# A change to a kernel

A Trainium2 kernel in raw Bass. Each change is traced through the code before it is run; then its result is given, and at the end why.

## The inputs

From the reference program:

~~~python
D_MODEL = 1024
BATCH = 1
SEQ = 1024
DEPTH = 1
CONV_WIDTH = D_MODEL
CONV_K = 3
N_Q_HEADS = 16
N_KV_HEADS = 4
HEAD_DIM = 64
ATTN_WIDTH = N_Q_HEADS * HEAD_DIM
KV_WIDTH = N_KV_HEADS * HEAD_DIM
WINDOW = 128
BLOCK = 128
N_BRANCHES = 2
EPS = 1e-6
NEG_INF = -1e30
IN_SIZES = (CONV_WIDTH, CONV_WIDTH, CONV_WIDTH, CONV_WIDTH,
            ATTN_WIDTH, KV_WIDTH, KV_WIDTH, ATTN_WIDTH,
            N_BRANCHES * D_MODEL)
IN_COLS = sum(IN_SIZES)
SPLIT_POINTS = tuple(int(c) for c in np.cumsum(IN_SIZES)[:-1])
N_MEM = 256
MIX_WIDTH = D_MODEL
POOL_WIDTH = MIX_WIDTH // 2
POOL_GROUPS = 4
POOL_GROUP_DIM = POOL_WIDTH // POOL_GROUPS
POOL_WINDOWS = (2, 4, 8, 16)
GLA_VALUE_WIDTH = MIX_WIDTH - POOL_WIDTH
GLA_KEY_WIDTH = GLA_VALUE_WIDTH // 2
GLA_HEADS = 4
GLA_DK = GLA_KEY_WIDTH // GLA_HEADS
GLA_DV = GLA_VALUE_WIDTH // GLA_HEADS
GLA_GATE_RANK = 16
GLA_GATE_NORMALIZER = 16.0
GLA_CHUNK = 64
OFF_Q = POOL_WIDTH
OFF_K = OFF_Q + GLA_KEY_WIDTH
XATTN_HEADS = 4
def setup_inputs(seed=0):
    out = dict(first_inputs(seed))
    for name, value in second_inputs(seed + 1).items():
        if name != "x":
            out[name + "_2"] = value
    return out
def setup_inputs(seed=0):
    import zlib
    import numpy as np
    out = dict(_drawn_inputs(seed))
    spreads = {}
    factors = {'q_norm_g': 8.0,
     'k_norm_g': 8.0,
     'sinks': 25.643,
     'gate_b': 8.0,
     'gk_b_2': 3.309,
     'gla_norm_w_2': 3.01,
     'norm_xattn_w_2': 8.0,
     'norm_mem_w_2': 7.201,
     'ffn_conv_b_2': 46.766,
     'norm_ffn_w_2': 8.0}
    for name, (base, spread) in spreads.items():
        noise = np.random.default_rng([zlib.crc32(name.encode()), seed]).standard_normal(out[name].shape)
        drawn = base * np.exp(spread * noise) if base else spread * noise
        out[name] = __import__('jax').numpy.asarray(drawn.astype(out[name].dtype))
    for name, factor in factors.items():
        out[name] = (out[name] * factor).astype(out[name].dtype)
    return out
~~~

## The kernel

This version passes the check below. Parts that the changes do not touch are left out, as marked.

~~~python
from contextlib import ExitStack
from itertools import accumulate
import concourse.bass as bass
from concourse import mybir
F32 = mybir.dt.float32
F32R = mybir.dt.float32r
U32 = mybir.dt.uint32
ALU = mybir.AluOpType
ACT = mybir.ActivationFunctionType
AX_X = mybir.AxisListType.X
P = 128
D = 1024
S = 1024
KT = D // P
HALF = 512
# ... lines 16 to 19 left out
HEADS, KV, DH = 16, 4, 64
MEM = 256
POOL_WINDOWS = (2, 4, 8, 16)
CHUNK = 64
XHEADS, XD = 4, 256
FF = 2816
FF_TILES = FF // P
# ... lines 27 to 44 left out
T_X = T_F + FILLERS
C_PLAIN = 2
# ... lines 47 to 54 stand in the diff
T_V = T_QK + 4
T_R = T_V + 4
# ... lines 57 to 69 left out
T_FF = T_XO + 8
PLAIN = 3
T_DN = T_FF + 2 * PLAIN
T_LAST = T_DN + 16
FORM_PAIRS = FF_TILES - PLAIN
WEIGHT_ORDER = ("a11", "s1", "a12", "s2", "s3", "a22", "s4")
# ... lines 76 to 84 left out
FFW = ROWS0
# ... lines 86 to 96 left out
    def link(self, ins):
        self.add(ins)
        self.eng.wait_ge(self.sem, self.value())
# ... lines 100 to 106 left out
def hybrid_then_mixer_kernel(nc, x, norm_g, w_in, conv_w, q_norm_g, k_norm_g, sinks, w_conv_out, w_attn_out,
# ... lines 108 to 112 left out
    with ctx:
        def sem(name):
            return ctx.enter_context(nc.semaphore(name))
        BIG = KT * S * 4
# ... lines 117 to 120 left out
        A, B, C, DD, E = (base0 + n * BIG for n in range(5))
        WRING = base0 + 5 * BIG
        def at(name, shape, dtype, offset):
            size = 4
            for n in shape[1:]:
                size *= n
            assert offset + size <= end0, (name, offset + size - end0)
            return nc.alloc_sbuf_tensor_at(name, shape, dtype, offset=offset)
        wbytes = KT * P * 4
        wraw = [at(f"wraw{n}", [P, KT, P], F32, WRING + n * wbytes) for n in range(2)]
        whi = [at(f"whi{n}", [P, KT, P], F32R, WRING + (2 + n) * wbytes) for n in range(2)]
        wlo = [at(f"wlo{n}", [P, KT, P], F32R, WRING + (4 + n) * wbytes) for n in range(2)]
# ... lines 133 to 140 left out
        R = keep("R", [P, S], F32)
# ... lines 142 to 149 left out
        hgb = keep("hgb", [P, 16], F32)
# ... lines 151 to 169 left out
        TMP = top[0]
# ... lines 171 to 204 left out
        C0, C1 = T_X % 2, 1 - T_X % 2
        CHK = KT // 2
# ... lines 207 to 220 left out
        cu2 = at("conv_u", [P, 2, S + 2], F32, TMP)
        cvb = at("c_form_v", [P, HALF], F32, late - 1536)
        tv = at("conv_result", [P, S], F32, E + 28672)
        zg = at("o_gate", [P, S], F32, TMP + 8224)
# ... lines 225 to 239 stand in the diff
        qk32 = at("qk32", [P, 4, S], F32, A)
        gv32 = at("gv32", [P, 4, S], F32, A + BIG // 2)
        r32 = at("r32", [P, 4, S], F32, B)
        pool32 = at("pool32", [P, 4, S], F32, B + BIG // 2)
# ... lines 244 to 287 left out
        HK = KT // 2
# ... lines 289 to 321 left out
        bank = [ctx.enter_context(nc.psum_tensor(f"bank{n}", [P, 2, HALF], F32)) for n in range(4)]
        def fill_bank(m):
            return (m - 2 * FILLERS) % 3
        def ps(n):
            return bank[n // 2][:, n % 2, :]
# ... lines 327 to 331 left out
        s_w = [sem(f"weights_loaded{n}") for n in range(2)]
        s_whi = sem("weights_hi")
        s_wlo = sem("weights_lo")
        s_acc = sem("acc_ready")
        s_free = sem("acc_free")
# ... lines 337 to 343 left out
        s_back = sem("x_back")
# ... lines 345 to 388 left out
        s_gt = sem("gate_tanh")
        s_conv_stored = sem("conv_stored")
        s_conv_back = [sem(f"conv_and_others_back{n}") for n in range(8)]
        s_chi = sem("conv_hi")
        s_clo = sem("conv_lo")
        s_mg = sem("merged_ready")
        s_mhi = sem("merged_hi")
        s_mlo = sem("merged_lo")
# ... lines 397 to 449 left out
        s_braw = sem("form_sums")
        s_bu = sem("form_terms")
        s_as = sem("weight_sums")
        s_ahi = sem("weight_forms_hi")
        s_alo = sem("weight_forms_lo")
        s_m = sem("form_products")
        s_cp = sem("form_copies")
        s_c = sem("form_results")
# ... lines 458 to 475 left out
        spill = nc.dram_tensor("x_spill", [P, KT * S], F32).ap()
        spill_v = spill.rearrange("p (k s) -> p k s", k=KT)
        conv_spill = nc.dram_tensor("conv_spill", [P, KT * S], F32).ap().rearrange("p (k s) -> p k s", k=KT)
        SPILLED = FILLERS + 2 * len(EXTRA_PAIRS)
        spilled_at = {c: n for n, c in enumerate(FILL_TILES + [c for pair in EXTRA_PAIRS for c in pair])}
        fill_spill = nc.dram_tensor("filler_spill", [P, SPILLED * S], F32).ap()\
            .rearrange("p (t s) -> p t s", t=SPILLED)
        o_spill = nc.dram_tensor("o_spill", [D, S], F32).ap()
        o_parts = o_spill.rearrange("(g d n) s -> g d n s", g=2, d=DH)
        FILLED, XR, OB, ZB, OS = s_conv_back[0:4], *s_conv_back[4:8]
        RING = 16 * FILLERS // 4
# ... lines 487 to 492 stand in the diff
        f_spill = nc.dram_tensor("ffn_spill", [P, FF_TILES * S], F32).ap().rearrange("p (t s) -> p t s", t=FF_TILES)
# ... lines 494 to 501 stand in the diff
            k0, h = {"b11": (0, 0), "b21": (HK, 0), "b22": (HK, 1), "t4": (0, 1)}[name]
# ... lines 503 to 527 left out
        def _(sp):
            def load(t, slot, src):
                if not isinstance(t, int) or t >= 2:
                    sp.wait_ge(s_wlo, t - 1)
                k = src.shape[1]
                sp.dma_start(wraw[slot][:, 0:k, :], src).then_inc(s_w[slot], 16)
            def loads(t0, n, *srcs):
                m = len(srcs)
                with sp.Fori(0, n // m) as i:
                    for j, (w, c, step) in enumerate(srcs):
                        load(m * i + (t0 + j), (t0 + j) % 2, w[:, :, bass.ds(i * step + c, 1), :]
                             .rearrange("p k t n -> p k (t n)"))
# ... lines 540 to 559 left out
            def load_conv(p, n):
# ... lines 561 to 565 left out
                sp.dma_start(wraw[slot][:, :, :], w1[:, :, c, :]).then_inc(s_w[slot], 16)
            sp.wait_ge(s_wlo, T_YB - 1)
            load_conv(0, 0)
            sp.wait_ge(s_wlo, T_YB)
            load_conv(0, 1)
            wa, wc = tiles(w_attn_out[0]), tiles(w_conv_out[0])
            for p in range(C_PAIRS):
                sp.wait_ge(s_as, 4 * p + 4)
                sp.wait_ge(s_alo, 7 * p + 3)
# ... lines 575 to 578 left out
                sp.wait_ge(s_alo, 7 * p + 6)
                if p < C_LAST:
                    load_conv(p + 1, 1)
                else:
# ... lines 583 to 591 stand in the diff
            w2v = tiles(win2[:, 8 * P:12 * P])
            w2g = tiles(win2[:, 12 * P:13 * P])
            w2r = tiles(win2[:, 12 * P + 16:16 * P + 16])
            loads(T_P, 4, (w2p, 0, 2), (w2p, 1, 2))
# ... lines 596 to 602 left out
            for j in range(len(X_TILES) + KT):
                t = T_XQ + j
                if j < len(X_TILES):
                    kind, n = X_TILES[j]
                    if kind == "o":
                        h, half = VO[n]
                        wo_h = xattn_wo_2[0][h * XD:(h + 1) * XD, half * HALF:(half + 1) * HALF]
                        if t >= 2:
                            sp.wait_ge(s_wlo, t - 1)
# ... lines 612 to 623 left out
            def load_gate(p):
                sp.dma_start(wraw[G0][:, :, :], gate_of(p + PLAIN)).then_inc(s_w[G0], 16)
# ... lines 626 to 695 left out
        def _(pool):
# ... lines 697 to 747 left out
            def load_x_again(n):
                cols = (slice(0, HALF), slice(HALF, 7 * P), slice(7 * P, S))[n]
                pool.wait_ge(OS, 32 * (4, 7, 8)[n])
                pool.wait_ge(XR if n else s_spill, 16 * n if n else 16 * KT)
                pool.dma_start(xr[:, :, cols], spill_v[:, :, cols]).then_inc(XR, 16)
# ... lines 753 to 766 left out
            def load_z(n):
                if n:
                    pool.wait_ge(s_og, n)
                pool.dma_start(zg[:, :], fill_spill[:, spilled_at[Z_A + n], :]).then_inc(ZB, 16)
            def store_conv(b):
# ... lines 772 to 781 stand in the diff
                    .then_inc(FILLED[e], 16)
            pool.wait_ge(s_braw, 16)
# ... lines 784 to 800 left out
                pool.wait_ge(FILLED[e], RING + 16)
# ... lines 802 to 811 stand in the diff
            built.link(pool.memset(cmask[0:CHUNK, CHUNK:P], 0.0))
# ... lines 813 to 823 stand in the diff
            pool.dma_start(pw[:, :, :], pool_w_2[0].rearrange("g c d -> c g d")).then_inc(s_pw_loaded, 16)
# ... lines 825 to 847 left out
        def _(pe):
            def each(sem, base):
                return lambda k, h: None if h else (sem, base + k + 1)
            def dense(t, slot, hi, lo, k_tiles=KT, ready=None, free=None):
                pe.wait_ge(s_wlo, t + 1)
                for h in range(2):
                    pe.wait_ge(s_free, 2 * t + (h - 3 if free is None else free[h]))
                    acc = ps(2 * slot + h)
                    for k in range(k_tiles):
                        if ready is not None and ready(k, h) is not None:
                            pe.wait_ge(*ready(k, h))
                        xh, xl = hi[:, k, h * HALF:(h + 1) * HALF], lo[:, k, h * HALF:(h + 1) * HALF]
                        pe.matmul(acc, whi[slot][:, k, :], xh, start=(k == 0), stop=False)
                        pe.matmul(acc, whi[slot][:, k, :], xl, start=False, stop=False)
                        last = pe.matmul(acc, wlo[slot][:, k, :], xh, start=False, stop=(k == k_tiles - 1))
                    last.then_inc(s_acc, 1)
# ... lines 864 to 1048 left out
            def conv_product(a, b, to, p, q, inc=1):
# ... lines 1050 to 1058 left out
                for k in range(CHK):
                    if p == 0 and b == "t4":
                        pe.wait_ge(s_klo, FORM0 + 12 + k + 1)
                    xh, xl = cform_of(b, k)
# ... lines 1063 to 1066 left out
            def conv_step(p, q):
# ... lines 1068 to 1070 left out
                pe.wait_ge(s_cp, 3 * p + 1)
                conv_product("s2", "t2", "y", p, q)
                conv_product(*(("s1", "t1", "z") if last else ("a12", "b21", "x")), p, q)
                pe.wait_ge(s_cp, 3 * p + 2)
# ... lines 1075 to 1077 left out
                else:
                    if p:
                        pe.wait_ge(s_c, 4 * p - 2)
                    conv_product("a11", "b11", "x", p + 1, 1 - q)
                pe.wait_ge(s_cp, 3 * p + 3)
                conv_product("a22", "t4", "y", p, q, 2 if last else 1)
                pe.wait_ge(s_c, 4 * p + 1)
                conv_product("s4", "b22", "z", p, q)
# ... lines 1086 to 1103 stand in the diff
                dense(t, t % 2, x2hi, x2lo)
            slot = T_GL % 2
            pe.wait_ge(s_wlo, T_GL + 1)
# ... lines 1107 to 1456 left out
            def last_steps(n):
                t, h, slot = T_LAST + n, n // KT, (T_LAST + n) % 2
                for k in range(FF_GROUPS[-1]):
# ... lines 1460 to 1462 left out
                    xh, xl = fhi[m][:, h * HALF:(h + 1) * HALF], flo[m][:, h * HALF:(h + 1) * HALF]
# ... lines 1464 to 1468 left out
            for n in range(2 * KT):
                pe.wait_ge(s_wlo, T_LAST + n + 1)
# ... lines 1471 to 1474 left out
            turn_result(2 * KT - 1)
# ... lines 1476 to 1482 stand in the diff
                n, m = 4 if T_W2P <= t < T_XQ else KT, 16 if t == T_GL else P
# ... lines 1484 to 1490 stand in the diff
                act.wait_ge(s_sum, 8 * (n + 1))
# ... lines 1492 to 1497 left out
            def par(dst, src):
                act.dma_start(dst, src).then_inc(s_par if n_par[0] else s_par1, 16)
# ... lines 1500 to 1503 left out
            for name, n in PARAM_ROWS:
                src = named[name]
                src = src.rearrange("a b (t n) -> (a b t) n", n=P) if name == "conv_w" \
# ... lines 1507 to 1810 left out
            act.wait_ge(s_acc, 2 * T_YB)
# ... lines 1812 to 1815 left out
            c_weight_hi("a22", 0)
            for p in range(C_PAIRS):
                conv_step(p, p % 2)
# ... lines 1819 to 1844 stand in the diff
                        split_at(i, 2, t0 + j + 2)
                        act.wait_ge(s_free, i * 4 + (2 * t0 + 2 * j + 2))
                        f = 2 * i + j
                        act.activation(hi[:, bass.ds(f, 1), :], resid[:, bass.ds(f, 1), :], ACT.Copy,
                                       scale=pcol[:, bass.ds(f + g, 1)]).then_inc(s_xhi, 1)
# ... lines 1850 to 2156 left out
            def y_begin(p, q):
                act.wait_ge(s_m, M0 + 1 if isinstance(p, int) and p == 0 else 7 * p + (M0 - 1))
                if not isinstance(p, int) or p >= 2:
                    act.wait_ge(s_c, 4 * p + (R0 - 6))
                act.activation(ps(FORM_BANKS[q]["y"]), ps(FORM_BANKS[q]["x"]), ACT.Copy).then_inc(s_cp, 1)
# ... lines 2162 to 2266 left out
        def _(dve):
            order = Tally(dve, s_dve)
            def split(t, slot):
                dve.wait_ge(s_whi, t + 1)
                n = 4 if isinstance(t, int) and T_W2P <= t < T_XQ else KT
                if isinstance(t, int) and t == T_GL:
                    dve.tensor_tensor(whi[slot][:, :, 16:32], wraw[slot][:, :, 0:16],
                                      whi[slot][:, :, 0:16].bitcast(F32), ALU.subtract).then_inc(s_wlo, 1)
                    return
                dve.tensor_tensor(wlo[slot][:, 0:n, :], wraw[slot][:, 0:n, :], whi[slot][:, 0:n, :].bitcast(F32),
                                  ALU.subtract).then_inc(s_wlo, 1)
# ... lines 2278 to 2569 left out
                    ins = dve.tensor_tensor(to, a12, caraw["s2"][:, :, :], ALU.subtract)
# ... lines 2571 to 2725 left out
            def merge(n, h):
                t = T_YB + n
                dve.wait_ge(s_gt, n + 1)
                dve.wait_ge(s_acc, 2 * t + h + 1)
# ... lines 2730 to 2765 stand in the diff
                        t, slot = 2 * i + (t0 + j), (t0 + j) % 2
                        f = 2 * i + j
                        if j == 0:
                            dve.wait_ge(s_back if n == 1 else s_x3_back, 16 * i + 16)
                        for h in range(2):
                            dve.wait_ge(s_acc, 2 * t + (h + 1))
                            r = resid[:, bass.ds(f, 1), h * HALF:(h + 1) * HALF].rearrange("p a n -> p (a n)")
                            dve.tensor_tensor(r, ps(2 * slot + h), r, ALU.add).then_inc(s_free, 1)
# ... lines 2774 to 2780 left out
            for g, w in enumerate(POOL_WINDOWS):
# ... lines 2782 to 2786 left out
                src, step, bufs = pool32[:, g, :], 1, (pa, pb)
                while step < w:
# ... lines 2789 to 2791 left out
                    src, step, bufs = dst, 2 * step, bufs[::-1]
# ... lines 2793 to 3096 left out
                    ins = dve.tensor_tensor(to, a12, araw["s2"][:, :, :], ALU.subtract)
# ... lines 3098 to 3356 left out
~~~

## The check

Each version is built for the chip and then run in the instruction-level simulator with its race detector on. The run must end, and the outputs must be finite and agree with the reference within bounds. A version can fail by a data race, a semaphore race, a deadlock, NaN or inf, wrong values, a read of memory that it has not written, or a refusal by the build. The simulator fills memory that was never written with NaN and refuses most reads of bytes that still belong to an earlier tile. The race detector takes semaphore waits and drains, with what follows from them, as order. Queue order serves between TensorE's matmuls and transposes, except in the row-tile case below; on another engine it does not order a compute instruction's write after an earlier compute instruction's read, whatever the distance. It also counts as data races, when nothing orders them, two engines on one PSUM bank and 32-partition quadrant, reads included; two matmuls from different row tiles of one tiling mode into one bank and quadrant; and two Pool instructions in which different Q7 cores both read or both write the same 16 partitions, the cores being counted from each operand's start partition. A wait on an engine's compute instruction covers its earlier compute instructions. Most reads of SBUF or PSUM bytes last written under another tensor's name are refused, padding included.

## Change 1, to the kernel above

~~~diff
--- before.py
+++ after.py
@@ -47,8 +47,8 @@
 CONV_PAIRS = 2 * KT - C_PLAIN
 C_PAIRS = CONV_PAIRS + len(EXTRA_PAIRS)
 T_YB = T_X + 2 * C_PLAIN
-T_YA = T_YB + 8
-T_WO = T_YA + 8
+Y_PAIRS = KT // 2
+T_WO = T_YB + 8
 T_P = T_WO + 8
 T_GL = T_P + 4
 T_QK = T_GL + 1
@@ -225,15 +225,28 @@
         o32 = at("o_again", [P, KT, S], F32, C)
         ohi = at("ohi", [P, KT, S], F32R, DD)
         olo = at("olo", [P, KT, S], F32R, C)
-        ycraw = at("yc_raw", [P, KT, S], F32, B)
-        ychi = at("yc_hi", [P, KT, S], F32R, A)
-        yclo = at("yc_lo", [P, KT, S], F32R, B)
         gate = [at(f"gate{n}", [P, S], F32, a) for n, a in enumerate((TMP + 8224, TMP))]
         h1 = at("h1", [P, HALF], F32, TMP + 12352)
         A, B, C, DD, E = C, DD, E, A, B
         merged = at("merged", [P, KT, S], F32, C)
         mhi = at("mhi", [P, KT, S], F32R, A)
-        mlo = at("mlo", [P, KT, S], F32R, B)
+        mlo = at("mlo", [P, KT, S], F32R, C)
+        yslot_at = {"s1": WRING + (2 + C0) * wbytes, "s3": WRING + (4 + C0) * wbytes,
+                    "s2": WRING + (2 + C1) * wbytes, "a12": WRING + (4 + C1) * wbytes,
+                    "a11": WRING + 6 * wbytes, "a22": A + 12288, "s4": TMP + 8224}
+        yahi = {n: at(f"y_{n}_hi", [P, CHK, P], F32R, a) for n, a in yslot_at.items()}
+        yalo = {n: at(f"y_{n}_lo", [P, CHK, P], F32R, a + 2048) for n, a in yslot_at.items()}
+        yaraw = {n: at(f"y_{n}_raw", [P, CHK, P], F32, yslot_at[n] + 2048) for n in ("s1", "s2", "s3")}
+        yaraw["s4"] = at("y_s4_raw", [P, CHK, P], F32, A + 8192)
+        yform_at = {"t1": DD, "b21": DD + 16384, "t2": E, "t3": E + 16384, "b11": A + 16384, "t4": B + 16384, "b22": B}
+        yfhi = {n: at(f"y_{n}_hi", [P, CHK, HALF], F32R, a) for n, a in yform_at.items()}
+        yflo = {n: at(f"y_{n}_lo", [P, CHK, HALF], F32R, a + 8192) for n, a in yform_at.items()}
+        yfraw = {n: at(f"y_{n}_raw", [P, CHK, HALF], F32, yform_at[n] + 8192) for n in ("t1", "t2", "t3", "t4", "b22")}
+        ystage = [at(f"yc_stage{n}", [P, 2, S], F32, C + 16384 + 8192 * n) for n in range(2)]
+        yb11 = [at(f"yc_b11_{n}", [P, 2, HALF], F32, a) for n, a in enumerate((C + 28672, TMP + 4096))]
+        ygate = at("y_gates", [P, 2, S], F32, TMP)
+        yu3 = at("y_form_u", [P, HALF], F32, TMP + 12352)
+        B, C = C, B
         resid = at("resid", [P, KT, S], F32, DD)
         x2hi = at("x2hi", [P, KT, S], F32R, E)
         x2lo = at("x2lo", [P, KT, S], F32R, C)
@@ -487,6 +500,11 @@
         BACK = (RING + 16, RING + 16, RING, RING, 16 * 3, 16 * KT, 16 * KT, 32 * KT)
         GATES, VO0 = s_vo_stored, 16 * KT
         FORM0 = 4
+        t4_spill = nc.dram_tensor("y_t4_spill", [P, CHK * HALF], F32).ap().rearrange("p (k s) -> p k s", k=CHK)
+        YF0, YB11, YT4, YB22 = 16, 16, 16 + CHK, 16 + 2 * CHK
+        YAS, YA0, YM, YCP, YC = 4 * C_PAIRS, 7 * C_PAIRS, 7 * C_PAIRS + 2, 3 * C_PAIRS, 4 * C_PAIRS
+        Y_LAST = Y_PAIRS - 1
+        Y_PAIR = [16 * ((T_WO + 1 - n) // 2 + 1 + C_PAIRS) for n in range(2)]
         CBANKS = ({"x": 0, "y": 1, "z": 6}, {"x": 2, "y": 3, "z": 4})
         vo_spill = nc.dram_tensor("mem_v_out_spill", [P, KT * KT * P], F32).ap()\
             .rearrange("p (f k n) -> p f k n", f=KT, k=KT)
@@ -494,8 +512,9 @@
         LASTP = FORM_PAIRS - 1
         C_LAST = C_PAIRS - 1
         C_PAIR = [16 * ((T_YB + 1 - n) // 2 + 1) for n in range(2)]
-        W_PAIR = [16 * ((T_DN + 1 - n) // 2 + 1 + C_PAIRS) for n in range(2)]
-        BRAW0, BU0, AS0, AHI0, M0, CP0, R0 = 16, 8, 4 * C_PAIRS, 7 * C_PAIRS, 7 * C_PAIRS + 1, 3 * C_PAIRS, 4 * C_PAIRS
+        W_PAIR = [16 * ((T_DN + 1 - n) // 2 + 1 + C_PAIRS + Y_PAIRS) for n in range(2)]
+        BRAW0, BU0, AS0, AHI0 = 32, 8, YAS + 4 * Y_PAIRS, YA0 + 7 * Y_PAIRS
+        M0, CP0, R0 = YM + 7 * Y_PAIRS + 1, YCP + 3 * Y_PAIRS, YC + 5 * Y_PAIRS
         TAP00, TAP0, SILU0 = KT, 4 * KT, KT
         FORM_BANKS = ({"x": 4, "y": 5, "z": 6}, {"x": 0, "y": 1, "z": 2})
         def x4_form(name, k):
@@ -583,9 +602,27 @@
                     load(T_YB + 1, (T_YB + 1) % 2, wa[:, :, 1, :])
             for n in range(2, 8):
                 load(T_YB + n, (T_YB + n) % 2, wa[:, :, n, :])
-            loads(T_YA, 8, (wc, 0, 2), (wc, 1, 2))
             wo = tiles(w_out[0])
-            loads(T_WO, 8, (wo, 0, 2), (wo, 1, 2))
+            def load_yc(p, n):
+                slot = C1 if n else C0
+                sp.dma_start(wraw[slot][:, :, :], wc[:, :, 2 * p + n, :]).then_inc(s_w[slot], 16)
+            sp.wait_ge(s_wlo, T_WO - 1)
+            load_yc(0, 0)
+            sp.wait_ge(s_wlo, T_WO)
+            load_yc(0, 1)
+            for p in range(Y_PAIRS):
+                sp.wait_ge(s_as, YAS + 4 * p + 4)
+                sp.wait_ge(s_alo, YA0 + 7 * p + 3)
+                if p < Y_LAST:
+                    load_yc(p + 1, 0)
+                else:
+                    load(T_WO, T_WO % 2, wo[:, :, 0, :])
+                sp.wait_ge(s_alo, YA0 + 7 * p + 6)
+                if p < Y_LAST:
+                    load_yc(p + 1, 1)
+                else:
+                    load(T_WO + 1, (T_WO + 1) % 2, wo[:, :, 1, :])
+            loads(T_WO + 2, 6, (wo, 2, 2), (wo, 3, 2))
             win2 = w_in_2[0]
             w2p = tiles(win2[:, 0:4 * P])
             w2q = tiles(win2[:, 4 * P:8 * P])
@@ -772,10 +809,17 @@
                 pool.wait_ge(s_tap, 4 * b + 4)
                 pool.dma_start(conv_spill[:, b, :], tv[:, :]).then_inc(s_conv_stored, 16)
             def load_gate(n):
-                if n >= 2:
+                to = ygate[:, n % 2, :] if n >= KT else gate[n % 2][:, :]
+                if n >= KT + 2:
+                    pool.wait_ge(s_mg, 3 * ((n - KT) // 2))
+                elif n == KT + 1:
+                    pool.wait_ge(s_clo, YB11 + CHK)
+                elif n == KT:
+                    pool.wait_ge(s_free, 2 * T_WO)
+                elif n >= 2:
                     pool.wait_ge(s_free, 2 * (T_YB + n - 2) + 2)
                 j = spilled_at[(G_A if n >= KT else G_B) + n % KT]
-                pool.dma_start(gate[n % 2][:, :], fill_spill[:, j, :]).then_inc(GATES[n % 2], 16)
+                pool.dma_start(to, fill_spill[:, j, :]).then_inc(GATES[n % 2], 16)
             def store_extra(e):
                 pool.wait_ge(s_c, 4 * (CONV_PAIRS + e) + 4)
                 pool.dma_start(fill_spill[:, FILLERS + 2 * e:FILLERS + 2 * e + 2, :], cu2[:, :, 2:2 + S])\
@@ -802,10 +846,53 @@
             load_gate(1)
             pool.wait_ge(s_m, 7 * C_PAIRS + 1)
             pool.wait_ge(s_conv_stored, 16 * KT)
-            for f in range(KT):
-                pool.dma_start(ycraw[:, f, :], conv_spill[:, f, :]).then_inc(s_conv_back[f], 16)
-            for n in range(2, 2 * KT):
+            def load_chunk(k):
+                if k >= 2:
+                    pool.wait_ge(s_clo, 4 * (k - 1))
+                    pool.wait_ge(s_conv_stored, 16 * (KT + k - 1))
+                for m in range(2):
+                    f = k + CHK * m
+                    pool.dma_start(ystage[k % 2][:, m, :], conv_spill[:, f, :]).then_inc(s_conv_back[f], 16)
+            def store_t4(k):
+                pool.wait_ge(s_braw, YF0 + 4 * k + 4)
+                if k:
+                    pool.wait_ge(s_conv_stored, 16 * (KT + k))
+                pool.dma_start(t4_spill[:, k, :], ystage[k % 2][:, 0, HALF:S]).then_inc(s_conv_stored, 16)
+            load_chunk(0)
+            load_chunk(1)
+            load_gate(2)
+            store_t4(0)
+            load_gate(3)
+            load_chunk(2)
+            store_t4(1)
+            load_gate(4)
+            load_chunk(3)
+            store_t4(2)
+            load_gate(5)
+            store_t4(3)
+            load_gate(6)
+            pool.wait_ge(s_clo, 4 * CHK)
+            for k in range(CHK):
+                pool.dma_start(yb11[k // 2][:, k % 2, :], conv_spill[:, k, 0:HALF]).then_inc(s_conv_back[k], 16)
+            load_gate(7)
+            pool.wait_ge(s_conv_stored, 16 * (KT + CHK))
+            pool.wait_ge(s_m, YM)
+            for k in range(CHK):
+                pool.dma_start(yfraw["t4"][:, k, :], t4_spill[:, k, :]).then_inc(s_conv_back[k], 16)
+            load_gate(KT + 1)
+            pool.wait_ge(s_acc, 2 * T_WO)
+            for k in range(CHK):
+                pool.dma_start(yfraw["b22"][:, k, :], conv_spill[:, CHK + k, HALF:S])\
+                    .then_inc(s_conv_back[CHK + k], 16)
+            load_gate(KT)
+            for n in range(KT + 2, 2 * KT):
                 load_gate(n)
+            pool.wait_ge(s_m, YM + 7 * Y_LAST + 5)
+            for n in range(4):
+                if n:
+                    pool.wait_ge(s_back, 16 * n)
+                pool.dma_start(resid[:, 2 * n:2 * n + 2, :], spill_v[:, 2 * n:2 * n + 2, :]).then_inc(s_back, 16)
+            pool.wait_ge(s_mg, 3 * Y_PAIRS)
             built.link(pool.memset(cmask[:, :], 1.0))
             built.link(pool.affine_select(out=cmask[:, :], in_=cmask[:, :], compare_op=ALU.is_ge, fill=0.0,
                                           base=0, pattern=[[1, P]], channel_multiplier=-1))
@@ -813,11 +900,6 @@
             for n in range(16):
                 built.link(pool.memset(rcnt[:, n:n + 1], 1.0 / (n + 1)))
             assert built.n == LATE_CONSTS
-            pool.wait_ge(s_acc, 2 * T_WO)
-            for n in range(4):
-                if n:
-                    pool.wait_ge(s_back, 16 * n)
-                pool.dma_start(resid[:, 2 * n:2 * n + 2, :], spill_v[:, 2 * n:2 * n + 2, :]).then_inc(s_back, 16)
             for f in range(KT):
                 sum_squares(1, f, f % 2)
             pool.wait_ge(s_ms, 4)
@@ -1086,18 +1168,70 @@
             conv_product("a11", "b11", "x", 0, 0)
             for p in range(C_PAIRS):
                 conv_step(p, p % 2)
-            for n in range(8):
+            for n in range(7):
                 if n == 1:
                     pe.wait_ge(s_c, 4 * C_LAST + 2)
                 dense(T_YB + n, (T_YB + n) % 2, ohi, olo,
                       ready=(lambda k, h: None if h else (s_zlo, k + 1)) if n == 0 else None)
-            dense(T_YA, T_YA % 2, ychi, yclo, ready=lambda k, h: None if h else (s_clo, k + 1))
-            for n in range(1, 8):
-                dense(T_YA + n, (T_YA + n) % 2, ychi, yclo)
+            def by_k(t, slot, hi, lo, order):
+                pe.wait_ge(s_wlo, t + 1)
+                pe.wait_ge(s_free, 2 * t - 2)
+                for n, k in enumerate(order):
+                    for h in range(2):
+                        acc = ps(2 * slot + h)
+                        xh, xl = hi[:, k, h * HALF:(h + 1) * HALF], lo[:, k, h * HALF:(h + 1) * HALF]
+                        pe.matmul(acc, whi[slot][:, k, :], xh, start=(n == 0), stop=False)
+                        pe.matmul(acc, whi[slot][:, k, :], xl, start=False, stop=False)
+                        last = pe.matmul(acc, wlo[slot][:, k, :], xh, start=False, stop=(n == KT - 1))
+                        if n == KT - 1:
+                            last.then_inc(s_acc, 1)
+                    if n == CHK - 1:
+                        last.then_inc(s_m, 1)
+            by_k(T_WO - 1, (T_WO - 1) % 2, ohi, olo, (4, 5, 6, 7, 0, 1, 2, 3))
+            def y_product(a, b, to, p, q, inc=1):
+                onto = (a, b) not in (("a11", "b11"), ("s1", "t1"))
+                pe.wait_ge(s_alo, YA0 + 7 * p + (WEIGHT_ORDER.index(a) + 1))
+                o = ps(CBANKS[q][to])
+                if p == 0 and to == "x":
+                    pe.wait_ge(s_free, 2 * T_WO - 2)
+                if p == 1 and to == "x":
+                    pe.wait_ge(s_free, 2 * T_WO)
+                for k in range(CHK):
+                    if p == 0 and b in ("b11", "t4", "b22"):
+                        pe.wait_ge(s_clo, {"b11": YB11, "t4": YT4, "b22": YB22}[b] + k + 1)
+                    xh, xl = yfhi[b][:, k, :], yflo[b][:, k, :]
+                    pe.matmul(o, yahi[a][:, k, :], xh, start=(k == 0 and not onto), stop=False, skip_group_check=True)
+                    pe.matmul(o, yahi[a][:, k, :], xl, start=False, stop=False, skip_group_check=True)
+                    last = pe.matmul(o, yalo[a][:, k, :], xh, start=False, stop=(k == CHK - 1), skip_group_check=True)
+                last.then_inc(s_m, inc)
+            def y_step(p, q):
+                last = p == Y_LAST
+                if not last:
+                    y_product("s1", "t1", "z", p, q)
+                pe.wait_ge(s_cp, YCP + 3 * p + 1)
+                y_product("s2", "t2", "y", p, q)
+                y_product(*(("s1", "t1", "z") if last else ("a12", "b21", "x")), p, q)
+                pe.wait_ge(s_cp, YCP + 3 * p + 2)
+                y_product("s3", "t3", "y", p, q)
+                if last:
+                    y_product("a12", "b21", "x", p, q)
+                else:
+                    if p:
+                        pe.wait_ge(s_mg, 3 * p - 1)
+                    y_product("a11", "b11", "x", p + 1, 1 - q)
+                pe.wait_ge(s_cp, YCP + 3 * p + 3)
+                y_product("a22", "t4", "y", p, q, 2 if last else 1)
+                pe.wait_ge(s_c, YC + 5 * p + 1)
+                y_product("s4", "b22", "z", p, q)
+            y_product("a11", "b11", "x", 0, 0)
+            for p in range(Y_PAIRS):
+                y_step(p, p % 2)
+            M_READY = {0: (2, 2, 5, 7, 7, 7, 8, 8), 1: (8, 8, 8, 8, 8, 8, 9, 9)}
             with pe.Fori(0, 4) as i:
                 for j in range(2):
-                    dense(2 * i + (T_WO + j), (T_WO + j) % 2, mhi, mlo,
-                          ready=lambda k, h: (s_mlo, k + h + 1) if h == 0 or k == KT - 1 else None)
+                    if j == 1:
+                        pe.wait_ge(s_mg, 3 * Y_LAST + 2)
+                    dense(2 * i + (T_WO + j), (T_WO + j) % 2, mhi, mlo, ready=lambda k, h: (s_mlo, M_READY[h][k]))
             dense(T_P, T_P % 2, x2hi, x2lo, ready=each(s_xlo, 0))
             mean_square(1)
             for t in range(T_P + 1, T_GL):
@@ -1476,7 +1610,7 @@
         @block.scalar
         def _(act):
             def split(t, slot):
-                pairs = (C_PAIRS if t >= T_YB else 0) + (FORM_PAIRS if t >= T_DN else 0)
+                pairs = (C_PAIRS if t >= T_YB else 0) + (Y_PAIRS if t >= T_WO else 0) + (FORM_PAIRS if t >= T_DN else 0)
                 act.wait_ge(s_w[slot], 16 * (t // 2 + 1 + pairs))
                 if t >= 2:
                     act.wait_ge(s_acc, 2 * (t - 1))
@@ -1484,7 +1618,7 @@
                 act.activation(whi[slot][:, 0:n, 0:m], wraw[slot][:, 0:n, 0:m], ACT.Copy).then_inc(s_whi, 1)
             def split_at(i, m, t0):
                 slot = t0 % 2
-                act.wait_ge(s_w[slot], i * (8 * m) + 16 * (t0 // 2 + 1 + C_PAIRS))
+                act.wait_ge(s_w[slot], i * (8 * m) + 16 * (t0 // 2 + 1 + C_PAIRS + Y_PAIRS))
                 act.wait_ge(s_acc, i * (2 * m) + 2 * (t0 - 1))
                 act.activation(whi[slot][:, :, :], wraw[slot][:, :, :], ACT.Copy).then_inc(s_whi, 1)
             def root(n):
@@ -1819,26 +1953,124 @@
             def gate_tanh(n):
                 act.wait_ge(GATES[n % 2], 16 * (n // 2 + 1))
                 c = n + 8 if n < KT else n - KT
-                act.activation(gate[n % 2][:, :], gate[n % 2][:, :], ACT.Tanh, scale=0.5, bias=hgb[:, c:c + 1])\
-                    .then_inc(s_gt, 1)
+                g = ygate[:, n % 2, :] if n >= KT else gate[n % 2][:, :]
+                act.activation(g, g, ACT.Tanh, scale=0.5, bias=hgb[:, c:c + 1]).then_inc(s_gt, 1)
+            def y_form_hi(name, k):
+                src = yfraw[name][:, k, :] if name in yfraw else None
+                if name in ("t1", "t2", "t3"):
+                    act.wait_ge(s_braw, YF0 + 4 * k + {"t1": 1, "t3": 2, "t2": 3}[name])
+                if name == "b21":
+                    act.wait_ge(s_conv_back[CHK + k], BACK[CHK + k] + 16)
+                    src = ystage[k % 2][:, 1, 0:HALF]
+                if name == "b11":
+                    act.wait_ge(s_conv_back[k], BACK[k] + 32)
+                    act.wait_ge(s_m, YM)
+                    src = yb11[k // 2][:, k % 2, :]
+                if name == "t4":
+                    act.wait_ge(s_conv_back[k], BACK[k] + 48)
+                if name == "b22":
+                    act.wait_ge(s_conv_back[CHK + k], BACK[CHK + k] + 32)
+                act.activation(yfhi[name][:, k, :], src, ACT.Copy).then_inc(s_chi, 1)
+            def y_weight_hi(name, p):
+                src = {"a11": wraw[C0][:, 0:CHK, :], "a12": wraw[C0][:, CHK:KT, :],
+                       "a22": wraw[C1][:, CHK:KT, :]}.get(name)
+                if src is None:
+                    act.wait_ge(s_as, YAS + 4 * p + {"s1": 1, "s2": 2, "s4": 3, "s3": 4}[name])
+                    src = yaraw[name][:, :, :]
+                else:
+                    at_ = C1 if name == "a22" else C0
+                    act.wait_ge(s_w[at_], 16 * p + Y_PAIR[at_])
+                if p == 0:
+                    if name == "a11":
+                        act.wait_ge(s_c, YC)
+                    if name in ("a12", "a22"):
+                        act.wait_ge(s_acc, 2 * T_WO)
+                    if name == "s4":
+                        act.wait_ge(s_free, 2 * T_WO - 2)
+                elif name == "a11":
+                    act.wait_ge(s_m, YM + (1 if p == 1 else 7 * p - 8))
+                elif name in ("a12", "a22", "s4"):
+                    act.wait_ge(s_m, YM + 7 * p + {"a12": -3, "a22": 0, "s4": 1}[name])
+                act.activation(yahi[name][:, :, :], src, ACT.Copy).then_inc(s_ahi, 1)
+            def y_begin(p, q):
+                act.wait_ge(s_m, YM + (7 * p - 1 if p else 1))
+                if p == 1:
+                    act.wait_ge(s_free, 2 * T_WO)
+                if p >= 2:
+                    act.wait_ge(s_mg, 3 * p - 4)
+                act.activation(ps(CBANKS[q]["y"]), ps(CBANKS[q]["x"]), ACT.Copy).then_inc(s_cp, 1)
+            def y_copy_v(p, q):
+                act.wait_ge(s_m, YM + 7 * p + (2 if p == Y_LAST else 3))
+                if p:
+                    act.wait_ge(s_mg, 3 * p)
+                act.activation(cvb[:, :], ps(CBANKS[q]["y"]), ACT.Copy).then_inc(s_cp, 1)
+            def y_copy_u3(p, q):
+                act.wait_ge(s_m, YM + 7 * p + (4 if p == Y_LAST else 5))
+                if p:
+                    act.wait_ge(s_mg, 3 * p - 2)
+                act.activation(yu3[:, :], ps(CBANKS[q]["y"]), ACT.Copy).then_inc(s_cp, 1)
+            def merged_hi(f, n, cols=slice(0, S)):
+                act.wait_ge(s_mg, n)
+                act.activation(mhi[:, f, cols], merged[:, f, cols], ACT.Copy).then_inc(s_mhi, 1)
             for n in range(KT):
                 gate_tanh(n)
-                split(T_YB + n + 2, (T_YB + n) % 2)
-                act.wait_ge(s_conv_back[n], BACK[n] + 16)
-                act.activation(ychi[:, n, :], ycraw[:, n, :], ACT.Copy).then_inc(s_chi, 1)
-            def merged_hi(f, n, cols):
-                act.wait_ge(s_mg, n)
-                act.activation(mhi[:, f, cols], merged[:, f, cols], ACT.Copy).then_inc(s_mhi, 1)
-            for n in range(KT - 1):
-                gate_tanh(KT + n)
-                if n:
-                    merged_hi(n - 1, 2 * n, slice(0, S))
-                split(T_YA + n + 2, (T_YA + n) % 2)
-            gate_tanh(2 * KT - 1)
-            merged_hi(KT - 2, 2 * KT - 2, slice(0, S))
-            merged_hi(KT - 1, 2 * KT - 1, slice(0, HALF))
-            split(T_WO + 1, (T_WO + 1) % 2)
-            merged_hi(KT - 1, 2 * KT, slice(HALF, S))
+                if n < KT - 2:
+                    split(T_YB + n + 2, (T_YB + n) % 2)
+                if n < CHK:
+                    y_form_hi("t1", n)
+                    y_form_hi("b21", n)
+                    y_form_hi("t3", n)
+                    y_form_hi("t2", n)
+            y_weight_hi("a11", 0)
+            y_weight_hi("s1", 0)
+            for k in range(CHK):
+                y_form_hi("b11", k)
+            y_weight_hi("a12", 0)
+            y_weight_hi("s2", 0)
+            y_weight_hi("s3", 0)
+            y_begin(0, 0)
+            y_weight_hi("a22", 0)
+            for k in range(CHK):
+                y_form_hi("t4", k)
+            def y_step(p, q):
+                y_weight_hi("s4", p)
+                if p == Y_LAST:
+                    y_copy_v(p, q)
+                    merged_hi(4, 3 * p)
+                    merged_hi(5, 3 * p)
+                    y_copy_u3(p, q)
+                    split(T_WO, T_WO % 2)
+                    act.wait_ge(s_alo, YA0 + 7 * p + 7)
+                    merged_hi(2, 6)
+                    gate_tanh(KT + 2 * p)
+                    gate_tanh(KT + 2 * p + 1)
+                    act.wait_ge(s_m, YM + 7 * p + 5)
+                    split(T_WO + 1, (T_WO + 1) % 2)
+                    merged_hi(7, 3 * p + 1, slice(HALF, S))
+                    act.wait_ge(s_m, YM + 7 * p + 7)
+                    merged_hi(3, 6)
+                    merged_hi(slice(6, 8), 3 * p + 2, slice(0, HALF))
+                    merged_hi(6, 3 * p + 3, slice(HALF, S))
+                    return
+                y_weight_hi("a11", p + 1)
+                y_copy_v(p, q)
+                if p == 0:
+                    for k in range(CHK):
+                        y_form_hi("b22", k)
+                if p == 1:
+                    merged_hi(0, 3)
+                    merged_hi(1, 3)
+                y_weight_hi("s1", p + 1)
+                y_weight_hi("a12", p + 1)
+                y_weight_hi("s2", p + 1)
+                y_copy_u3(p, q)
+                y_weight_hi("s3", p + 1)
+                gate_tanh(KT + 2 * p)
+                gate_tanh(KT + 2 * p + 1)
+                y_begin(p + 1, 1 - q)
+                y_weight_hi("a22", p + 1)
+            for p in range(Y_PAIRS):
+                y_step(p, p % 2)
             def residual(n, t0, hi, g):
                 with act.Fori(0, 4) as i:
                     for j in range(2):
@@ -2730,36 +2962,184 @@
                 dve.scalar_tensor_tensor(out=h1[:, :], in0=gate[n % 2][:, h * HALF:(h + 1) * HALF], scalar=1.0,
                                          in1=ps(2 * (t % 2) + h), op0=ALU.add, op1=ALU.mult).then_inc(s_free, 1)
                 dve.wait_ge(s_free, 2 * t + h + 1)
-                m = merged[:, n % KT, h * HALF:(h + 1) * HALF]
-                if n < KT:
-                    order.link(dve.tensor_scalar(m, h1[:, :], 0.5, None, ALU.mult))
-                else:
-                    dve.scalar_tensor_tensor(out=m, in0=h1[:, :], scalar=0.5, in1=m, op0=ALU.mult,
-                                             op1=ALU.add).then_inc(s_mg, 1)
-                    dve.wait_ge(s_mg, 2 * (n - KT) + h + 1)
-            def merged_lo(f, n, cols):
+                if h == 0 and n in (4, 6):
+                    dve.wait_ge(s_conv_stored, 16 * (KT + (3 if n == 4 else 4)))
+                order.link(dve.tensor_scalar(merged[:, n, h * HALF:(h + 1) * HALF], h1[:, :], 0.5, None, ALU.mult))
+            def merged_lo(f, n, cols=slice(0, S)):
                 dve.wait_ge(s_mhi, n)
                 dve.tensor_tensor(mlo[:, f, cols], merged[:, f, cols], mhi[:, f, cols].bitcast(F32), ALU.subtract)\
                     .then_inc(s_mlo, 1)
-            for n in range(KT):
+            def y_form_lo(name, k, n):
+                dve.wait_ge(s_chi, n)
+                src = yfraw[name][:, k, :] if name in yfraw else \
+                    ystage[k % 2][:, 1, 0:HALF] if name == "b21" else yb11[k // 2][:, k % 2, :]
+                dve.tensor_tensor(yflo[name][:, k, :], src, yfhi[name][:, k, :].bitcast(F32), ALU.subtract)\
+                    .then_inc(s_clo, 1)
+            def y_forms(k):
+                m = YF0 + 4 * k
+                dve.wait_ge(s_conv_back[k], BACK[k] + 16)
+                dve.wait_ge(s_conv_back[CHK + k], BACK[CHK + k] + 16)
+                b11, b12, b21, b22 = (ystage[k % 2][:, a, h * HALF:(h + 1) * HALF] for a in range(2) for h in range(2))
+                t1, t2, t3 = (yfraw[n][:, k, :] for n in ("t1", "t2", "t3"))
+                dve.tensor_tensor(t1, b12, b11, ALU.subtract).then_inc(s_braw, 1)
+                dve.tensor_tensor(t3, b22, b12, ALU.subtract).then_inc(s_braw, 1)
+                dve.wait_ge(s_braw, m + 1)
+                dve.tensor_tensor(t2, b22, t1, ALU.subtract).then_inc(s_braw, 1)
+                dve.wait_ge(s_braw, m + 3)
+                dve.tensor_tensor(b12, b21, t2, ALU.subtract).then_inc(s_braw, 1)
+                dve.wait_ge(s_braw, m + 4)
+                for n, name in enumerate(("t1", "b21", "t3", "t2")):
+                    y_form_lo(name, k, 4 * k + n + 1)
+            def y_weight_sum(name, p):
+                g, v = wraw[C0], wraw[C1]
+                a11, a12, a21, a22 = g[:, 0:CHK, :], g[:, CHK:KT, :], v[:, 0:CHK, :], v[:, CHK:KT, :]
+                to = yaraw[name][:, :, :]
+                if name == "s1":
+                    dve.wait_ge(s_w[C1], 16 * p + Y_PAIR[C1])
+                    if p:
+                        dve.wait_ge(s_m, YM + 7 * p - 5)
+                    else:
+                        dve.wait_ge(s_acc, 2 * (T_WO - 1))
+                    ins = dve.tensor_tensor(to, a21, a22, ALU.add)
+                if name == "s2":
+                    dve.wait_ge(s_w[C0], 16 * p + Y_PAIR[C0])
+                    if p:
+                        dve.wait_ge(s_m, YM + 7 * p - 4)
+                    else:
+                        dve.wait_ge(s_acc, 2 * T_WO)
+                    dve.wait_ge(s_as, YAS + 4 * p + 1)
+                    ins = dve.tensor_tensor(to, yaraw["s1"][:, :, :], a11, ALU.subtract)
+                if name == "s4":
+                    if p:
+                        dve.wait_ge(s_alo, YA0 + 7 * p)
+                    dve.wait_ge(s_as, YAS + 4 * p + 2)
+                    ins = dve.tensor_tensor(to, a12, yaraw["s2"][:, :, :], ALU.subtract)
+                if name == "s3":
+                    if p:
+                        dve.wait_ge(s_m, YM + 7 * p - 2)
+                    ins = dve.tensor_tensor(to, a11, a21, ALU.subtract)
+                ins.then_inc(s_as, 1)
+            def y_weight_lo(name, p):
+                src = {"a11": wraw[C0][:, 0:CHK, :], "a12": wraw[C0][:, CHK:KT, :],
+                       "a22": wraw[C1][:, CHK:KT, :]}.get(name)
+                dve.wait_ge(s_ahi, YA0 + 7 * p + (WEIGHT_ORDER.index(name) + 1))
+                if name == "s1":
+                    dve.wait_ge(s_as, YAS + 4 * p + 2)
+                if name == "s2":
+                    dve.wait_ge(s_as, YAS + 4 * p + 3)
+                if src is None:
+                    src = yaraw[name][:, :, :]
+                dve.tensor_tensor(yalo[name][:, :, :], src, yahi[name][:, :, :].bitcast(F32), ALU.subtract)\
+                    .then_inc(s_alo, 1)
+            def y22(p, q):
+                dve.wait_ge(s_cp, YCP + 3 * p + 3)
+                dve.tensor_tensor(yu3[:, :], ps(CBANKS[q]["z"]), yu3[:, :], ALU.add).then_inc(s_c, 1)
+            def y22_gated(p):
+                dve.wait_ge(s_gt, KT + 2 * p + 2)
+                dve.wait_ge(s_c, YC + 5 * p + 1)
+                dve.scalar_tensor_tensor(out=yu3[:, :], in0=ygate[:, 1, HALF:S], scalar=1.0, in1=yu3[:, :],
+                                         op0=ALU.add, op1=ALU.mult).then_inc(s_c, 1)
+            def y22_merged(p):
+                dve.wait_ge(s_c, YC + 5 * p + 2)
+                m = merged[:, 2 * p + 1, HALF:S]
+                dve.scalar_tensor_tensor(out=m, in0=yu3[:, :], scalar=0.5, in1=m, op0=ALU.mult, op1=ALU.add)\
+                    .then_inc(s_mg, 1)
+            def y11_y21_gated(p, q):
+                dve.wait_ge(s_m, YM + 7 * p + 7)
+                xy = bank[CBANKS[q]["x"] // 2][:, :, :]
+                dve.scalar_tensor_tensor(out=xy, in0=ygate[:, :, 0:HALF], scalar=1.0, in1=xy,
+                                         op0=ALU.add, op1=ALU.mult).then_inc(s_c, 1)
+            def y11_y21_merged(p, q):
+                dve.wait_ge(s_c, YC + 5 * p + 3)
+                m = merged[:, 2 * p:2 * p + 2, 0:HALF]
+                dve.scalar_tensor_tensor(out=m, in0=bank[CBANKS[q]["x"] // 2][:, :, :], scalar=0.5, in1=m,
+                                         op0=ALU.mult, op1=ALU.add).then_inc(s_mg, 1)
+            def y12(p, q):
+                dve.wait_ge(s_m, YM + 7 * p + 8)
+                dve.tensor_tensor(cvb[:, :], ps(CBANKS[q]["z"]), cvb[:, :], ALU.add).then_inc(s_c, 1)
+            def y12_gated(p):
+                dve.wait_ge(s_c, YC + 5 * p + 4)
+                dve.scalar_tensor_tensor(out=cvb[:, :], in0=ygate[:, 0, HALF:S], scalar=1.0, in1=cvb[:, :],
+                                         op0=ALU.add, op1=ALU.mult).then_inc(s_c, 1)
+            def y12_merged(p):
+                dve.wait_ge(s_c, YC + 5 * p + 5)
+                m = merged[:, 2 * p, HALF:S]
+                dve.scalar_tensor_tensor(out=m, in0=cvb[:, :], scalar=0.5, in1=m, op0=ALU.mult, op1=ALU.add)\
+                    .then_inc(s_mg, 1)
+            for n in range(KT - 1):
                 for h in range(2):
                     merge(n, h)
-                split(T_YB + n + 2, (T_YB + n) % 2)
-                dve.wait_ge(s_chi, n + 1)
-                dve.tensor_tensor(yclo[:, n, :], ycraw[:, n, :], ychi[:, n, :].bitcast(F32), ALU.subtract)\
-                    .then_inc(s_clo, 1)
-            for n in range(KT - 1):
-                for h in range(2):
-                    merge(KT + n, h)
-                split(T_YA + n + 2, (T_YA + n) % 2)
-                if n:
-                    merged_lo(n - 1, n, slice(0, S))
-            merge(2 * KT - 1, 0)
-            merged_lo(KT - 2, KT - 1, slice(0, S))
-            merged_lo(KT - 1, KT, slice(0, HALF))
-            merge(2 * KT - 1, 1)
-            split(T_WO + 1, (T_WO + 1) % 2)
-            merged_lo(KT - 1, KT + 1, slice(HALF, S))
+                if n < KT - 2:
+                    split(T_YB + n + 2, (T_YB + n) % 2)
+                if n < CHK:
+                    y_forms(n)
+            y_weight_lo("a11", 0)
+            y_weight_sum("s1", 0)
+            for k in range(CHK):
+                y_form_lo("b11", k, YB11 + k + 1)
+            y_weight_sum("s2", 0)
+            y_weight_lo("s1", 0)
+            y_weight_sum("s4", 0)
+            y_weight_sum("s3", 0)
+            y_weight_lo("a12", 0)
+            y_weight_lo("s2", 0)
+            merge(KT - 1, 0)
+            merge(KT - 1, 1)
+            y_weight_lo("s3", 0)
+            y_weight_lo("a22", 0)
+            for k in range(CHK):
+                y_form_lo("t4", k, YT4 + k + 1)
+            def y_step(p, q):
+                if p:
+                    y12(p - 1, 1 - q)
+                y_weight_lo("s4", p)
+                if p:
+                    y12_gated(p - 1)
+                if p == Y_LAST:
+                    y12_merged(p - 1)
+                    merged_lo(4, 3)
+                    merged_lo(5, 4)
+                    y22(p, q)
+                    split(T_WO, T_WO % 2)
+                    merged_lo(2, 5)
+                    y22_gated(p)
+                    y22_merged(p)
+                    split(T_WO + 1, (T_WO + 1) % 2)
+                    y11_y21_gated(p, q)
+                    merged_lo(7, 6, slice(HALF, S))
+                    y11_y21_merged(p, q)
+                    merged_lo(3, 7)
+                    merged_lo(slice(6, 8), 8, slice(0, HALF))
+                    return
+                y_weight_lo("a11", p + 1)
+                if p:
+                    y12_merged(p - 1)
+                if p == 0:
+                    for k in range(CHK):
+                        y_form_lo("b22", k, YB22 + k + 1)
+                y_weight_sum("s1", p + 1)
+                if p == 1:
+                    merged_lo(0, 1)
+                    merged_lo(1, 2)
+                y_weight_sum("s2", p + 1)
+                y_weight_lo("s1", p + 1)
+                y_weight_sum("s4", p + 1)
+                y_weight_lo("a12", p + 1)
+                y22(p, q)
+                y_weight_sum("s3", p + 1)
+                y_weight_lo("s2", p + 1)
+                y_weight_lo("s3", p + 1)
+                y22_gated(p)
+                y11_y21_gated(p, q)
+                y22_merged(p)
+                y11_y21_merged(p, q)
+                y_weight_lo("a22", p + 1)
+            for p in range(Y_PAIRS):
+                y_step(p, p % 2)
+            y12(Y_LAST, Y_LAST % 2)
+            y12_gated(Y_LAST)
+            y12_merged(Y_LAST)
+            merged_lo(6, 9, slice(HALF, S))
             def residual(n, t0, hi, lo, g):
                 with dve.Fori(0, 4) as i:
                     for j in range(2):
~~~

### Trace

1. The hunks, in order:
 - Constants: `T_YA` goes, `Y_PAIRS` = 4, `T_WO = T_YB + 8`.
 - Buffers: `ychi`, `yclo` and `ycraw` go. Weight slots, forms, `ystage`, `yb11`, `ygate` and `yu3` arrive, `mlo` moves onto `merged`, and B and C swap.
 - Bases: `t4_spill`, YF0…YC, `Y_PAIR`, and shifted W_PAIR, BRAW0, AS0, M0, R0.
 - SP: `load_yc` pairs replace the `T_YA` loads.
 - Pool: gates, chunk loads, `store_t4`, reloads of b11, t4 and b22, and an earlier `resid` load.
 - PE: `by_k`, `y_product`, `y_step`, `M_READY`.
 - ACT and DVE: forms, weight halves, sums, copies, gated merges, splits.

2. Do the weight-load counts still meet the waits? `T_WO` has the parity of `T_YB`, so slot C0 holds T_WO. Before the y loads, slot n has had (T_WO+1-n)//2 tiles and C_PAIRS pair loads. `Y_PAIR[n]` is 16 times that plus one. `split` adds C_PAIRS + Y_PAIRS from T_WO. `loads(T_WO + 2, 6, (wo, 2, 2), (wo, 3, 2))` takes columns 2…7 in three trips. Counts agree.

3. `s_m` by hand. Conv ends at 7*C_PAIRS+1, and `by_k` adds one at its fourth k, giving YM. Then a11(0) is YM+1; s1, s2, a12, s3, a11(1), a22, s4 are +2…+8. Trip 1 covers +9…+15, trip 2 +16…+22. The last trip gives s2 +23, s1 +24, s3 +25, a12 +26, a22 +28 (inc 2), s4 +29. M0 = YM+29 is the new base. `y_copy_v` on p=3 waits 7p+2 = 23 and `y_copy_u3` waits 25; both match.

4. Are weight slots overwritten early? For p=1 the waits are s1 sum YM+2, s2 sum +3, a12 hi +4, s3 sum +5, a22 hi +7, s4 hi +8, a11 hi +1. Each equals the last reader of trip 0. On p=3 `split(T_WO)` overwrites whi[C0] after +25 (s1 read at 24), and `split(T_WO+1)` waits `YM + 7 * p + 5` = 26, after a12. Closed.

5. PSUM. The passing guard `if n == 1: pe.wait_ge(s_c, 4 * C_LAST + 2)` fits C1 = 1, so dense slots use banks 0,1 and 2,3. Pair 0 has x=0, y=1, z=6; pair 1 has x=2, y=3, z=4. p=0 waits `s_free` 2*T_WO-2, p=1 waits 2*T_WO. a11(2) into bank 0 waits `s_mg` 2, the merge that reads banks 0,1. `T_WO + 1` waits `s_mg` 11. y starts as an ACT copy; the Trainium skill's PSUM page states that a non-start matmul adds only where the written bit is set. The dense tiles set those bits in banks 1 and 3, and nothing clears them. `y11_y21_gated` has one PSUM input and fp32 output, so it is legal.

6. Merged halves. ACT order is 0, 1, 4, 5, 2, 7R, 3, 6-7L, 6R, giving `s_mhi` 1…9; DVE waits the same numbers. `M_READY[0]` = (2,2,5,7,7,7,8,8) and [1] ends 9,9, so each k is covered. mhi[2] sits on the s4 raw bytes and follows `s_alo` 7p+7; mhi[3] sits on a22 and follows +28; mhi[4..7] sit on b11, whose last product is +20. `mlo` over `merged` is elementwise in place, after the ACT read.

7. Gates. `ygate[0]` lies on `gate[1]` and its load waits `s_free` 2*T_WO; `ygate[1]` lies on `yb11[1]` and waits `s_clo` YB11+4. Later loads wait `s_mg` 3, 6, 9, the last merges of the preceding pair. `resid` covers t1 and b21 and waits YM+26, after s1 and a12. Closed.

8. Could the last trip deadlock? ACT: s4 hi, copy v, halves 4 and 5, copy u3, `split(T_WO)`, tanh 14 and 15 (loads wait `s_mg` 9, produced at the start of DVE trip 3). DVE then reaches y22, whose `s_c` lets PE issue s4. No cycle appears.

9. Staging. `load_chunk(2)` waits `s_clo` 4 and the stored t4 of chunk 0, and `load_chunk(3)` waits 8 and chunk 1. merge(4) and merge(6) wait stores 3 and 4. b21's low half precedes them on DVE. Does merge(7) overwrite `yb11[0]` at C+28672 too early? It follows DVE b11 and, through `s_chi`, ACT b11. The DVE instructions before it wait on later results, so the reads are ordered.

10. Semaphore reuse on `s_conv_back[k]`, k = 0…3. Three DMAs raise it: the chunk to BACK+16, b11 to BACK+32 (`yb11[k // 2][:, k % 2, :]`), t4 to BACK+48. Chunk to b11: Pool waits `s_clo` 16, which follows DVE's wait for the chunk. Closed.

11. b11 to t4: what proves the b11 DMA finished before the t4 DMA is issued? Pool between them runs `load_gate(7)`, `wait_ge(s_conv_stored, 16 * (KT + CHK))` and `wait_ge(s_m, YM)`. `load_gate(7)` waits the merge of tile T_YB+5, produced before DVE's b11 work. The stores counted are those of t4, issued earlier from `ystage`. YM comes from `by_k`, which waits `s_wlo` T_WO and `s_free` 2*T_WO-4, both before b11 in DVE and ACT order. None depends on the b11 DMA or on `y_form_hi("b11", k)`.

12. The consumer is `act.wait_ge(s_conv_back[k], BACK[k] + 32)`. If both DMAs were in flight at that wait, part of b11's 16 and some of t4's could make up 32. The Trainium skill's DMA page states that two DMAs sharing a semaphore in flight can pass such a wait early, and that DMAs through one engine or queue are not ordered. Does anything else close it? Elsewhere Pool does wait on the semaphore between DMAs (`wait_ge(s_back, 16 * n)`; XR in `load_x_again`); here there is no such line. b22 on `s_conv_back[CHK + k]` differs: its chunk was consumed before `s_clo` 16.

13. Weighing: arithmetic, slots, banks and order of waits hold. The one place that this trace does not close is the b11/t4 pair of DMAs on one semaphore. If an order is missing there, it is missing on every schedule, although in time b11 likely lands early. If it is reported, it should be as a wait met by different increments, ahead of any wrong b11 data. The remaining doubt is whether the detector treats Pool's DMA queue as ordered. Forecast: a semaphore race on `s_conv_back[0..3]`.

Verdict before the run: it fails with a semaphore race (chance of passing: 34 in 100).

### Result

The version passed the check. It also gave the right result on a Trainium2 chip.

## Why change 1 passed

A near version failed with a semaphore race:

~~~text
SemaphoreRace: DVE (I-17022) waits for semaphore $167 conv_stored >= 176, which can be met by Pool (I-1361) (incremented it to 176) and also by Pool (I-1365) (incremented it to 192): on hardware the wait may pass after either.
~~~

From that version to this one:

~~~diff
--- before.py
+++ after.py
@@ -856,4 +856,6 @@
             def store_t4(k):
                 pool.wait_ge(s_braw, YF0 + 4 * k + 4)
+                if k:
+                    pool.wait_ge(s_conv_stored, 16 * (KT + k))
                 pool.dma_start(t4_spill[:, k, :], ystage[k % 2][:, 0, HALF:S]).then_inc(s_conv_stored, 16)
             load_chunk(0)
~~~

The easiest place to break was the counter `s_conv_stored`, which the four t4 stores share. `merge(4)` overwrites `ystage[0]` and waits `16 * (KT + (3 if n == 4 else 4))`, which is 16 * 11 = 176 for n = 4 (KT = 8). The count must mean that store 2, the last reader of that stage, has landed.

Store 3 waits `s_braw` from `y_forms(3)`, which DVE runs before `merge(4)`. It can therefore be in flight at that wait. In the near version nothing held store 3 behind store 2, and the message says 176 "can be met by Pool (I-1361) (incremented it to 176) and also by Pool (I-1365) (incremented it to 192)". By the counts these are stores 2 and 3: the conv stores bring the semaphore to 16 * KT = 128, and each t4 store adds 16.

This version adds `if k: pool.wait_ge(s_conv_stored, 16 * (KT + k))` before each store but the first. Store 3 is then issued only at 176, so 176 cannot include any of its increments. The rule is the message's, and the Trainium skill's DMA page agrees: two DMAs in flight on one semaphore can fill each other's count, and a queue does not order their completions.

The b11 and t4 loads on `s_conv_back[k]` are a different matter. The printed Pool waits show no such order there. For k of 1 and above, ACT reaches that wait only after its own wait for YM, the count that also releases t4.

The trace in hindsight. Step 13 went wrong. It turned a missing Pool wait between the b11 and t4 loads into a forecast of a reported race, while its own text said "in time b11 likely lands early". Apart from a doubt about Pool's DMA queue, it took the missing Pool wait for a missing order. Step 11 stands by the printed lines: `pool.wait_ge(s_m, YM)` does not depend on b11's arrival. The passing version still has that pair. One right chip result does not prove the order.

Step 9 visited the decisive counter but of its merge waits wrote only "merge(4) and merge(6) wait stores 3 and 4". It did not ask whether a later store could fill 176, nor quote the line in `store_t4` that prevents it. Step 12 said other Pool loads wait between DMAs and missed the same pattern in `store_t4`. The printed `if k:` wait, beside the `s_braw` wait and DVE's order, would have shown before the run that this counter was deliberately closed.

To carry over. When several DMAs raise one semaphore and a consumer waits for an intermediate count, check that each later DMA is issued only after the earlier ones' full count or after that consumer's wait, or that the consumer already knows the earlier ones complete when it reaches the wait. Keep a Pool wait missing between two DMAs apart from a forecast that the checker will report it.
